# A change to a kernel

A Trainium2 kernel in raw Bass. Each change is traced through the code before it is run; then its result is given, and at the end why.

## The inputs

From the reference program:

~~~python
D_MODEL = 1024
BATCH = 1
SEQ = 256
DEPTH = 2
HEAD_DIM = 64
EPS = 1e-6
DA_HEADS = 4
DA_QK = HEAD_DIM
DA_V = 2 * HEAD_DIM
DA_WIDTH = DA_HEADS * DA_V
Q_BLOCK = 128
ROPE_THETA = 500000.0
ROT_DIM = HEAD_DIM // 4
SC_WIDTH = 256
SC_GROUPS = 4
CONV_W = 3
GLA_HEADS = 4
GLA_DK = 32
GLA_DV = 64
GLA_KW = GLA_HEADS * GLA_DK
GLA_VW = GLA_HEADS * GLA_DV
GLA_GATE_RANK = 16
GLA_GATE_TEMP = 16.0
GLA_CHUNK = 64
MIX_WIDTH = DA_WIDTH + SC_WIDTH + GLA_VW
IN_SIZES = (DA_HEADS * 2 * DA_QK, DA_HEADS * 2 * DA_QK, DA_WIDTH,
            SC_WIDTH, SC_WIDTH, SC_WIDTH,
            GLA_KW, GLA_KW, GLA_VW, GLA_VW, GLA_GATE_RANK)
IN_WIDTH = 3088
PEER_HEADS = 8
PEER_NKEYS = 128
PEER_EXPERTS = PEER_NKEYS * PEER_NKEYS
PEER_HALF = 128
PEER_QDIM = 2 * PEER_HALF
PEER_TOPK = 16
PEER_TOKEN_BLOCK = 128
GRID_W = 64
CTX_LEN = 256
N_MOD = 6
NORM_EPS = 1e-6
LN_EPS = 1e-5
A_WIDTH = 3 * D_MODEL // 4
A_HEAD_DIM = 64
A_HEADS = A_WIDTH // A_HEAD_DIM
A_RANK_W = 64
A_RANK_A = 64
def setup_inputs(seed=0):
    out = dict(first_inputs(seed))
    for name, value in second_inputs(seed + 1).items():
        if name != "x":
            out[name + "_2"] = value
    return out
def setup_inputs(seed=0):
    import zlib
    import numpy as np
    out = dict(_drawn_inputs(seed))
    spreads = {}
    factors = {'diff_norm': 2.687,
     'gla_norm': 3.771,
     'norm_ffn': 3.918,
     'l0_norm1_2': 4.778,
     'l0_w2_2': 7.631,
     'l0_a0_2': 4.387,
     'l0_lnx_g_2': 29.627,
     'l0_lnx_b_2': 29.146,
     'l0_norm2_2': 12.306,
     'l1_mod_b_2': 3.251,
     'l1_norm1_2': 8.0,
     'l1_q_norm_2': 8.0,
     'l1_k_norm_2': 8.0,
     'l1_dw_b_2': 64.0,
     'l1_cn_g_2': 64.0,
     'l1_cn_b_2': 64.0,
     'l1_norm2_2': 35.703,
     'norm_f_2': 7.949}
    for name, (base, spread) in spreads.items():
        noise = np.random.default_rng([zlib.crc32(name.encode()), seed]).standard_normal(out[name].shape)
        drawn = base * np.exp(spread * noise) if base else spread * noise
        out[name] = jnp.asarray(drawn.astype(out[name].dtype))
    for name, factor in factors.items():
        out[name] = (out[name] * factor).astype(out[name].dtype)
    return out
~~~

## The kernel

This version passes the check below. Parts that the changes do not touch are left out, as marked.

~~~python
from contextlib import ExitStack, contextmanager
from itertools import chain
import numpy as np
import concourse.bass as bass
from concourse import mybir
F32 = mybir.dt.float32
U32 = mybir.dt.uint32
I32 = mybir.dt.int32
ALU = mybir.AluOpType
ACT = mybir.ActivationFunctionType
AX_X = mybir.AxisListType.X
P = 128
# ... lines 13 to 21 left out
PK_H, PK_KEYS, PK_TOP = 8, 128, 16
# ... lines 23 to 30 left out
CH = 32
# ... lines 32 to 45 left out
    row, col = p[:, None] % CH, np.arange(CH)[None, :]
# ... lines 47 to 66 left out
    same = p[:, None] // 64 == p[None, :] // 64
# ... lines 68 to 78 left out
def stage(nc, *signals):
# ... lines 80 to 89 left out
def linker(engine, sem):
    count = [0]
# ... lines 92 to 96 left out
def view(ap, *dims, off=0):
    return bass.AP(ap.tensor, ap.offset + off, [list(ap.ap[0])] + [list(d) for d in dims])
# ... lines 99 to 102 left out
        self.ps = ps
# ... lines 104 to 113 left out
        self.chunk_of = tiles["chunk_of"]
# ... lines 115 to 121 left out
    tiles = {name: ctx.enter_context(nc.sbuf_tensor(f"c_{name}", [P, consts[name].shape[1]], F32)) for name in names}
    with stage(nc, "consts_in") as (block, consts_in):
        @block.sync
        def _(sp):
            for name in names:
                sp.dma_start(tiles[name][:], consts[name]).then_inc(consts_in, 16)
            sp.wait_ge(consts_in, 16 * len(names))
    return tiles
def setup(nc, ctx, consts):
    tiles = load_consts(nc, ctx, consts, [name for name in consts if name not in MIXER_CONSTS])
    banks = [ctx.enter_context(nc.psum_tensor(f"bank{i}", [P, 512], F32)) for i in range(8)]
    return Core(banks, tiles)
def norm_stage(nc, c, X, T, gain, H, HT, mods=(), early=()):
    per = T // max(len(mods), 1)
    with ExitStack() as s:
# ... lines 137 to 139 left out
        st = s.enter_context(nc.sbuf_tensor(f"st{_n[0]}", [P, 4, T], F32))
# ... lines 141 to 208 left out
def linear_stage(nc, c, W, n_chunks, width, lhs, T, put, rows=P, gate=None, first=None):
# ... lines 210 to 212 left out
    with ExitStack() as s:
        wb = [first if b == 0 and first is not None else s.enter_context(nc.sbuf_tensor(f"wb{_n[0]}_{b}", [P, kt, width], F32))
              for b in range(nb)]
        tmp = s.enter_context(nc.sbuf_tensor(f"gated{_n[0]}", [P, width], F32)) if gate else None
        with stage(nc, "w_in0", "w_in1", "w_free0", "w_free1", "sums0", "sums1", "banks_free0", "banks_free1", "dve_step",
# ... lines 218 to 223 left out
            def _(sp):
                load_all(sp, load, w_in, pairs, n_chunks, first)
# ... lines 226 to 247 left out
            def _(dve):
                dve.sem_inc(banks_free[0], 1)
                dve.sem_inc(banks_free[1], 1)
                def store(i, b):
                    for t in range(T):
                        dve.wait_ge(sums[b], i * T + t + 1)
                        src = c.ps[b * 4 + t][0:rows, 0:width]
                        if gate:
# ... lines 256 to 259 left out
                            src = tmp[:]
# ... lines 261 to 270 left out
def linear_t_stage(nc, c, W, n_chunks, blocks, HT, tokens, put, first=None):
# ... lines 272 to 284 left out
            def _(sp):
                load_all(sp, load, w_in, pairs, n_chunks, first)
# ... lines 287 to 329 left out
        def _(pe):
            for n, (src, dst) in enumerate(jobs):
                k = src.shape[0]
                pe.transpose(slot(n, dst.shape[0]), src, c.ident[0:k, 0:k]).then_inc(turned, 1)
        @block.scalar
        def _(act):
            for n, (src, dst) in enumerate(jobs):
                if (n // 4) % 2 == 0:
                    act.wait_ge(turned, min(n - n % 4 + 4, len(jobs)))
                    act.copy(dst, slot(n, dst.shape[0])).then_inc(act_stored, 1)
        @block.vector
        def _(dve):
            for n, (src, dst) in enumerate(jobs):
                if (n // 4) % 2 == 1:
                    dve.wait_ge(turned, min(n - n % 4 + 4, len(jobs)))
                    dve.tensor_copy(dst, slot(n, dst.shape[0])).then_inc(dve_stored, 1)
PK_CHUNK = 4
PARTS = ((0, 0, 2), (0, 2, 4), (0, 4, 8), (1, 0, 4), (1, 4, 8))
# ... lines 348 to 356 left out
        self.at = 0
# ... lines 358 to 370 left out
    for _ in range(n):
        next(steps, None)
def peer(nc, c, X, H, w_q, room, per_head, u, v, base, gate_row=None):
# ... lines 374 to 377 left out
    with ExitStack() as s:
# ... lines 379 to 388 left out
        row = room.part(SLOTS)
# ... lines 390 to 404 left out
        with stage(nc, "keys_turned", "keys_out", "projected", "queries_out", "scored", "scores_out", "step", "shifted",
# ... lines 406 to 411 left out
            def _(sp):
                for n in range(1, CHUNKS):
                    sp.dma_start(w_q_chunk(ring, n), W[:, :, n * PK_CHUNK * P:(n + 1) * PK_CHUNK * P]).then_inc(w_in[n], 16)
# ... lines 415 to 436 left out
            def _(pe):
# ... lines 438 to 453 left out
                def score(p):
                    t, first, last = PARTS[p]
# ... lines 456 to 475 left out
            def _(act):
                def queries(*heads):
                    for h in heads:
                        act.wait_ge(projected, h + 1)
                        act.copy(QT[:, 2 * h:2 * h + 2, :].rearrange("p a b -> p (a b)"), c.ps[h % 4][:]).then_inc(queries_out, 1)
                def scores(p):
                    t, first, last = PARTS[p]
# ... lines 483 to 488 left out
                def exps(p):
                    t, first, last = PARTS[p]
                    act.wait_ge(shifted, p + 1)
                    act.activation(shift[:, t, first:last], shift[:, t, first:last], ACT.Exp).then_inc(exped, 1)
# ... lines 493 to 509 left out
            def _(dve):
# ... lines 511 to 537 left out
                def search(p):
                    t, first, last = PARTS[p]
                    nh = last - first
                    hs, rows = slice(first, last), slice(2 * first, 2 * last)
                    slots, off = slice(first * PK_TOP, last * PK_TOP), first * 2 * PK_TOP
# ... lines 543 to 589 left out
                def dot(t, n):
                    m = t * SLOTS + n
                    dve.wait_ge(landed[m % RING], 16 * (m // RING + 1))
                    dve.tensor_tensor_reduce(out=ring[:, m % RING, :], in0=ring[:, m % RING, :], in1=H[:, t, :],
                                             scale=1.0, scalar=0.0, op0=ALU.mult, op1=ALU.add,
# ... lines 595 to 611 left out
                def sums(t):
                    for n in range(SLOTS):
                        m = (T + t) * SLOTS + n
                        to = acc[:, n % 2, :]
# ... lines 616 to 667 left out
            def _(sp):
                sp.dma_start(pos[:], positions).then_inc(pos_in, 16)
# ... lines 670 to 688 left out
            def _(act):
                act.wait_ge(reduced, 1)
                act.activation(ROPE[:], ang[:], ACT.Sin)
# ... lines 692 to 708 left out
        def _(act):
            act.wait_ge(mean_sq, 1)
            act.activation(st[:, 2 * n:3 * n], st[:, n:2 * n], ACT.Sqrt).then_inc(root, 1)
def first_block(nc, c, I, X, scratch, consts):
    T = 2
    with ExitStack() as fb:
# ... lines 715 to 720 left out
        with nc.Fori(0, 2) as L:
            def row(name):
                return I[name][bass.ds(L, 1)].rearrange("a d -> (a d)")
            with ExitStack() as mx:
# ... lines 725 to 732 left out
                with ExitStack() as s:
                    first = s.enter_context(nc.sbuf_tensor("w_in_first", [P, KT, IN1 // 8], F32))
# ... lines 735 to 755 left out
def differential_attention(nc, c, I, L, LC, ROPE, PR, O, MT):
    with ExitStack() as s:
# ... lines 758 to 765 left out
        SM = sb("SM", [P, 2, 2, 2 * P])
# ... lines 767 to 775 left out
            def _(sp):
                for n, name in enumerate(("lam_q1", "lam_k1", "lam_q2", "lam_k2")):
                    sp.dma_start(LV[:, n, :], bcast_row(I[name][bass.ds(L, 1)].rearrange("a d -> (a d)"), P)).then_inc(vec_in, 16)
                sp.dma_start(gain[:], bcast_row(I["diff_norm"][bass.ds(L, 1)].rearrange("a d -> (a d)"), P)).then_inc(vec_in, 16)
                sp.wait_ge(vec_in, 80)
            @block.scalar
            def _(act):
                act.wait_ge(dotted, 2)
                act.activation(lst[:, 2:4], lst[:, 0:2], ACT.Exp).then_inc(exped, 1)
# ... lines 785 to 807 left out
        with nc.Fori(0, DA_HEADS) as h:
            with stage(nc, "q_staged", "scored", "dve_step", "shifted", "exped", "a_ready", "a_turned", "at_stored", "summed") as (
# ... lines 810 to 851 left out
                def _(act):
# ... lines 853 to 857 left out
                    for b in range(2):
                        act.wait_ge(a_turned, 2 * b + 2)
                        act.copy(AT[:, b], c.ps[2 + b][:, 0:2 * P].rearrange("p (a b) -> p a b", a=2)).then_inc(at_stored, 1)
# ... lines 861 to 882 left out
def gla(nc, c, I, L, PR, OG, MT, scratch, early):
    E = GLA_DV
    S_ = 2 * P
    with ExitStack() as s:
# ... lines 887 to 904 left out
        PARTS = 8
        EP = E // PARTS
        with stage(nc, "w_in", "v_out", "gated", "neg_ready", "act_step", "soft_ready", "dve_step", "alpha_ready", "kv_ready",
# ... lines 908 to 928 left out
            def _(pool):
                for n in range(1, PARTS):
                    outer(pool, n).then_inc(kv_ready, 1)
            @block.tensor
            def _(pe):
                pe.wait_ge(w_in, 48)
                pe.matmul(c.ps[0][:, 0:S_], w2[:], LT[:], start=True, stop=True).then_inc(gated, 1)
                for n in range(PARTS):
                    pe.wait_ge(q_done, n + 1)
# ... lines 938 to 944 left out
            def _(dve):
# ... lines 946 to 954 left out
                for n in range(PARTS):
# ... lines 956 to 960 left out
                    dve.scalar_tensor_tensor(part(n), part(n), GLA_DK ** -0.5, view(GQ[:], [0, EP], [1, S_]),
                                             ALU.mult, ALU.mult).then_inc(q_done, 1)
# ... lines 963 to 966 left out
            def _(act):
# ... lines 968 to 972 left out
                act.activation(al[:, 0, :], al[:, 3, :], ACT.Exp, scale=-1.0 / 16.0).then_inc(alpha_ready, 1)
# ... lines 974 to 976 left out
            def _(sp):
                sp.dma_start(*early).then_inc(early_in, 16)
                sp.wait_ge(early_in, 16)
            @block.scalar
            def _(act):
                act.activation(sq[:].rearrange("p (t n) -> p t n", t=2), PR[:, :, COL_GR:COL_GR + 4 * E], ACT.Sigmoid).then_inc(sig, 1)
            @block.vector
            def _(dve):
                link = linker(dve, dve_step)
                dve.wait_ge(sig, 1)
                s3 = sq[:].rearrange("p (t n) -> p t n", t=2)
                link(dve.tensor_tensor(s3, s3, PR[:, :, COL_GR:COL_GR + 4 * E], ALU.mult))
                link(dve.tensor_tensor(OGb[:], OGb[:], s3, ALU.mult))
# ... lines 990 to 1003 left out
            def _(sp):
                sp.dma_start(cond[0:8, :], I["c_ctx"].rearrange("(k p) -> k p", p=P)).then_inc(cond_in, 16)
                sp.dma_start(cond[8:16, :], I["c"].rearrange("b (k p) -> (b k) p", p=P)).then_inc(cond_in, 16)
                sp.dma_start(out[:], bcast_row(bias, 2)).then_inc(bias_in, 16)
                sp.wait_ge(bias_in, 16)
            @block.scalar
            def _(act):
                act.wait_ge(cond_in, 32)
                act.activation(sil[:], cond[:], ACT.Sigmoid).then_inc(sig, 1)
            @block.vector
            def _(dve):
                dve.wait_ge(sig, 1)
                dve.tensor_tensor(sil[:], sil[:], cond[:], ALU.mult).then_inc(silu_done, 1)
# ... lines 1017 to 1022 left out
            def _(sp):
                sp.dma_start(rows_out, out[:]).then_inc(rows_stored, 16)
                sp.wait_ge(rows_stored, 16)
# ... lines 1026 to 1056 left out
                def _(sp):
                    for q in range(nq):
                        sp.dma_start(GR[:, q, :], bcast_row(mod_row(q + layer, 2), P)).then_inc(gate_in, 16)
                    sp.wait_ge(gate_in, 16 * nq)
# ... lines 1061 to 1077 left out
def rwkv_fourier(nc, c, w, HT, Z, CP, W_first, first_scope):
    S_ = 4 * P
    NB = A_BLK
    with ExitStack() as s:
# ... lines 1082 to 1084 left out
        with ExitStack() as s2:
            rows = s2.enter_context(nc.sbuf_tensor("rw_rows", [96, P], F32))
            at = {}
            with stage(nc, "rows_in") as (block, rows_in):
                @block.sync
                def _(sp):
                    r = 0
                    for name, n in (("shift_prev", 21), ("shift_next", 21), ("w0", 12), ("a0", 12), ("k_k", 6), ("k_a", 6),
                                    ("r_k", 6), ("lnx_g", 6), ("lnx_b", 6)):
                        src = w(name)
                        if len(src.shape) == 2:
                            src = src.rearrange("a b -> (a b)")
                        sp.dma_start(rows[r:r + n, :], src.rearrange("(n p) -> n p", p=P)).then_inc(rows_in, 16)
# ... lines 1098 to 1115 left out
                def _(dve):
                    link = linker(dve, dve_step)
                    link(dve.tensor_tensor(SHC[:], CP[:, 0:21], CP[:, 21:42], ALU.add))
                    link(dve.tensor_scalar(SHC[:], SHC[:], -1.0, 1.0, ALU.mult, ALU.add))
# ... lines 1120 to 1137 left out
                    def _(act):
                        for n in range(3):
                            act.wait_ge(shifted, n + 1)
                            act.copy(Z[:, bass.ds(g * 3 + n, 1), :].rearrange("p a b -> p (a b)"),
                                     t1[:, n].rearrange("p q t -> p (q t)"))
# ... lines 1143 to 1153 left out
                def _(sp):
                    sp.dma_start(W2[:], w("w2").rearrange("d r n -> (d r) n")).then_inc(w2_in, 16)
                    sp.dma_start(A2[:], w("a2").rearrange("d r n -> (d r) n")).then_inc(w2_in, 16)
                    sp.wait_ge(w2_in, 32)
# ... lines 1158 to 1172 left out
                def _(pe):
                    for b in range(NB):
                        pe.wait_ge(squared, b + 1)
                        pe.matmul(c.ps[b][:], c.ones64[:], sq[:, b, :], start=True, stop=True).then_inc(summed, 1)
                @block.scalar
                def _(act):
                    act.activation(Z[:, 18, :], Z[:, 18, :], ACT.Tanh)
                    act.activation(Z[:, 20, :], Z[:, 20, :], ACT.Sigmoid)
                    for b in range(NB):
                        act.wait_ge(summed, b + 1)
                        act.activation(sq[:, b, :], c.ps[b][:], ACT.Sqrt).then_inc(root, 1)
# ... lines 1184 to 1187 left out
def rwkv_group(nc, c, d, g, Z, KK, BON, W2, A2, CP, KAC, HB, at, OUT):
    S_ = 4 * P
    NB = A_BLK
    NC = S_ // CH
    GB = 2
    order = reverse if d else forward
    def flat(buf, n, rows=slice(0, P)):
        return buf[rows, bass.ds(n, 1), :].rearrange("p a b -> p (a b)")
    with ExitStack() as s:
        def sb(name, shape, dt=F32):
            return s.enter_context(nc.sbuf_tensor(f"g{d}_{name}", shape, dt))
        def sb_in(scope, name, shape):
            return scope.enter_context(nc.sbuf_tensor(f"g{d}_{name}", shape, F32))
        RPs = sb("RPs", [P, GB, S_])
        YPs = sb("YPs", [P, GB, S_])
        MTs = sb("MTs", [P, NC, GB, 64])
        Gs = sb("Gs", [P, NC, GB, 64])
        with ExitStack() as s2:
            def st(name, shape, dt=F32):
                return s2.enter_context(nc.sbuf_tensor(f"g{d}_{name}", shape, dt))
            AR = st("AR", [P, 2, S_])
# ... lines 1209 to 1211 left out
            tok = st("tok", [P, 4, 4, P])
            with nc.Fori(0, GB) as lb:
                b = g * GB + lb
                with ExitStack() as s3:
# ... lines 1216 to 1226 left out
                    with stage(nc, "staged", "projected", "sig_done", "dve_step", "kd_done", "summed", "cum_done", "exps") as (
                            block, staged, projected, sig_done, dve_step, kd_done, summed, cum_done, exps):
                        @block.scalar
                        def _(act):
                            act.copy(wd[:, 0, :], W2[:, bass.ds(b * P, P)]).then_inc(staged, 1)
                            act.copy(wd[:, 1, :], A2[:, bass.ds(b * P, P)]).then_inc(staged, 1)
# ... lines 1233 to 1239 left out
                            act.activation(e_neg[:], cum[:], ACT.Exp, scale=-1.0).then_inc(exps, 1)
# ... lines 1241 to 1250 left out
                        def _(dve):
# ... lines 1252 to 1278 left out
                            link(dve.tensor_tensor(forward(BK[:, 1, :]), order(kd[:]), forward(e_neg[:]), ALU.mult))
                            for n in range(2):
                                dve.tensor_tensor(BKh[:, n, :].rearrange("p (c t) -> p c t", t=CH),
                                                  BK[:, n, :].rearrange("p (c t) -> p c t", t=CH),
                                                  view(e_now[:], [CH, NC], [0, CH], off=CH - 1), ALU.mult)
                            link(dve.tensor_tensor(MTs[:, :, bass.ds(lb, 1), :].rearrange("p c a k -> p c (a k)"), view(c.eye64[:], [0, NC], [1, 64]),
                                                   view(e_now[:], [CH, NC], [0, 64], off=CH - 1), ALU.mult))
                with ExitStack() as s4:
# ... lines 1287 to 1304 stand in the diff
                            return slice(64 * g, 64 * g + 64)
                        def lines(g, first, step, count):
# ... lines 1307 to 1316 stand in the diff
                        def _(pe):
                            for g in range(2):
                                hp = side(g)
                                for t in range(4):
                                    for q in range(4):
                                        qp, tt = slice(CH * q, CH * (q + 1)), slice(t * P + CH * q, t * P + CH * (q + 1))
                                        pe.matmul(c.ps[2 + g][qp, t * CH:(t + 1) * CH], AR[hp, 0, tt], BK[hp, 0, tt],
                                                  start=True, stop=True, tile_position=(64 * g, CH * q))
                                        for n in range(2):
                                            ins = pe.matmul(c.ps[g][qp, t * P + n * 64:t * P + (n + 1) * 64], BK[hp, n, tt],
                                                            AR[hp, :, tt], start=True, stop=True, tile_position=(64 * g, CH * q))
# ... lines 1328 to 1342 stand in the diff
                                for n, src in enumerate((AR[:, 0, tt], BKh[:, 0, tt], BKh[:, 1, tt], VR[:, tt])):
                                    ins = pe.transpose(c.ps[4 + t][:, n * P:(n + 1) * P], src, c.ident[:])
                                ins.then_inc(turned, 1)
                            level(0)
                            turn(0)
                            turn(1)
                            level(1)
# ... lines 1350 to 1392 stand in the diff
                                for t in range(4):
                                    m_to, g_to = slice(t * 64, (t + 1) * 64), slice((4 + t) * 64, (5 + t) * 64)
                                    for g in range(2):
                                        pe.matmul(c.ps[4 + q][side(g), m_to], UA[qp, 4 * g + t, side(1 - g)], tok[qp, t, 1, side(g)],
                                                  start=True, stop=True, tile_position=(CH * q, 64 * g))
                                    for g in range(2):
                                        pe.matmul(c.ps[4 + q][side(g), g_to], tok[qp, t, 1, side(g)], UA[qp, 4 * g + t, side(g)],
                                                  start=True, stop=False, tile_position=(CH * q, 64 * g))
                                    for g in range(2):
                                        ins = pe.matmul(c.ps[4 + q][side(g), g_to], tok[qp, t, 2, side(g)], tok[qp, t, 3, side(g)],
                                                        start=False, stop=True, tile_position=(CH * q, 64 * g))
# ... lines 1404 to 1427 stand in the diff
                            square(1)
                            store_turned(2)
                            store_turned(3)
                            square(2)
                            act.wait_ge(tok_out, 4)
                            for g in range(2):
                                js = slice(4 * g, 4 * g + 4)
                                act.copy(BB[:, js, side(1 - g)], tok[:, :, 0, side(g)]).then_inc(b_out, 1)
# ... lines 1436 to 1444 stand in the diff
                                act.wait_ge(yr, g + 1)
# ... lines 1446 to 1473 stand in the diff
                                dve.tensor_tensor(CM[:, js, 2, :], four(c.ps[2 + g][:, 0:P]), view(c.chunk_lower[:], [0, 4], [1, CH]),
                                                  ALU.mult)
                                link(dve.tensor_tensor(SM[:, js].rearrange("p a b c -> p a (b c)"), four(c.ps[g][:]),
                                                       view(c.chunk_masks[:], [0, 4], [1, 4 * CH]), ALU.mult))
                                link(dve.tensor_tensor(CM[:, js, 0, :], SM[:, js, 0, :], view(c.chunk_half[:], [0, 4], [1, CH]),
                                                       ALU.mult))
# ... lines 1480 to 1497 stand in the diff
                            for g in range(2):
                                dve.wait_ge(ub, g + 1)
                                ua = UA[:, 4 * g:4 * g + 4, :]
                                dve.tensor_tensor(ua, ua, four(c.ps[6 + g][:]), ALU.add).then_inc(ub_out, 1)
                            dve.wait_ge(r_out, 2)
                            dve.tensor_tensor(flat(YPs, lb), flat(YPs, lb), c.ps[2][:], ALU.add)
                            dve.tensor_tensor(flat(RPs, lb), flat(RPs, lb), AR[:, 1, :], ALU.add)
                            for q in range(4):
                                dve.wait_ge(q_done, q + 1)
                                m = MTs[:, q:NC:4, bass.ds(lb, 1), :].rearrange("p c a k -> p c (a k)")
                                dve.tensor_tensor(m, m, c.ps[4 + q][:, 0:256].rearrange("p (c k) -> p c k", k=64), ALU.add)
                                gq = Gs[:, q:NC:4, bass.ds(lb, 1), :].rearrange("p c a k -> p c (a k)")
                                dve.tensor_copy(gq, c.ps[4 + q][:, 256:512].rearrange("p (c k) -> p c k", k=64))
        SS = sb("SS", [P, NC + 1, GB, 64])
        with stage(nc, "zeroed", "moved", "stepped", "read_out", "dve_step") as (
                block, zeroed, moved, stepped, read_out, dve_step):
            @block.tensor
            def _(pe):
                for n in range(NC):
                    pe.wait_ge(zeroed, 1) if n == 0 else pe.wait_ge(stepped, 2 * n)
                    for h in range(2):
                        hp = slice(64 * h, 64 * h + 64)
# ... lines 1520 to 1523 left out
                    for k in range(GB):
                        for h in range(2):
                            hp = slice(64 * h, 64 * h + 64)
# ... lines 1527 to 1530 left out
            def _(dve):
                link = linker(dve, dve_step)
                dve.memset(SS[:, 0], 0.0).then_inc(zeroed, 1)
                for n in range(NC):
                    for h in range(2):
                        hp = slice(64 * h, 64 * h + 64)
                        dve.wait_ge(moved, 2 * n + h + 1)
                        dve.tensor_tensor(SS[hp, n + 1], c.ps[2 * (n % 2) + h][hp, 0:GB * 64].rearrange("p (a b) -> p a b", a=GB),
                                          Gs[hp, n], ALU.add).then_inc(stepped, 1)
                dve.wait_ge(read_out, 1)
                for k in range(GB):
                    for h in range(2):
                        hp = slice(64 * h, 64 * h + 64)
# ... lines 1544 to 1549 left out
def rwkv_finish(nc, c, w, Z, BON, CP, at, OUT):
    S_ = 4 * P
    def flat(buf, n):
        return buf[:, bass.ds(n, 1), :].rearrange("p a b -> p (a b)")
    with ExitStack() as s:
# ... lines 1555 to 1562 left out
            def _(sp):
                sp.dma_start(G2[:], w("g2")).then_inc(g2_in, 16)
                sp.wait_ge(g2_in, 16)
        with nc.Fori(0, A_BLK // 2) as pair:
            with stage(nc, "staged", "y_ready", "mean", "sq_ready", "var", "var_ready", "root", "gated", "dve_step") as (
                    block, staged, y_ready, mean, sq_ready, var, var_ready, root, gated, dve_step):
                @block.scalar
                def _(act):
                    for i in range(2):
                        act.copy(gs[:, i], G2[:, bass.ds((pair * 2 + i) * P, P)]).then_inc(staged, 1)
                    for i in range(2):
                        act.wait_ge(var_ready, i + 1)
                        act.activation(rt[:, i], rt[:, i], ACT.Sqrt).then_inc(root, 1)
# ... lines 1576 to 1587 left out
                def _(dve):
                    link = linker(dve, dve_step)
                    for i in range(2):
                        dve.tensor_copy(y[:, i], flat(OUT, pair * 2 + i)).then_inc(y_ready, 1)
# ... lines 1592 to 1608 left out
def fourier_mix(nc, c, F, OUT):
    with ExitStack() as s:
        PQ = s.enter_context(nc.sbuf_tensor("PQ", [P, 4, 2, SEQ], F32))
        with stage(nc, "over_t", "stored", "over_c", "dve_step") as (block, over_t, stored, over_c, dve_step):
            jobs = [(q, m) for q in range(2) for m in range(2)]
# ... lines 1614 to 1626 left out
            def _(act):
                for j in range(4):
                    act.wait_ge(over_t, j + 1)
                    act.copy(PQ[:, j].rearrange("p a b -> p (a b)"), c.ps[j][:]).then_inc(stored, 1)
            @block.vector
            def _(dve):
                for j, (q, m) in enumerate(jobs):
                    dve.wait_ge(over_c, j + 1)
                    dve.tensor_copy(OUT[:, 6 + m, q * SEQ:(q + 1) * SEQ], c.ps[4 + j][:, 0:SEQ]).then_inc(dve_step, 1)
def attention_conv(nc, c, w, HT, PR, CW_columns, W_first, first_scope):
    NQ, NKV, DH = 12, 4, 64
    COLK, COLV, COLU = 768, 1024, 1280
    with ExitStack() as s:
# ... lines 1640 to 1652 left out
        with ExitStack() as s2:
# ... lines 1654 to 1658 left out
            with stage(nc, "gain_in", "copied", "copied_k") as (block, gain_in, copied, copied_k):
                @block.sync
                def _(sp):
                    sp.dma_start(qk_gain[:, 0, :], bcast_row(w("q_norm"), P)).then_inc(gain_in, 16)
                    sp.dma_start(qk_gain[:, 1, :], bcast_row(w("k_norm"), P)).then_inc(gain_in, 16)
                    sp.wait_ge(gain_in, 32)
                @block.vector
                def _(dve):
                    dve.tensor_copy(QN[:], PR[:, 2:4, 0:NQ * DH]).then_inc(copied, 1)
                @block.scalar
                def _(act):
                    act.copy(KN[:], PR[:, :, COLK:COLK + NKV * DH]).then_inc(copied_k, 1)
# ... lines 1671 to 1694 left out
        with ExitStack() as s2:
            qs = s2.enter_context(nc.sbuf_tensor("at_qs", [DH, 3, 2 * P], F32))
            SM = s2.enter_context(nc.sbuf_tensor("at_SM", [P, 6, 4 * P], F32))
            AT = s2.enter_context(nc.sbuf_tensor("at_AT", [P, 2, 4, P], F32))
            st = s2.enter_context(nc.sbuf_tensor("at_st", [P, 4, 6], F32))
            scale = DH ** -0.5
            units = [(j, b) for j in range(3) for b in range(2)]
            with nc.Fori(0, NKV) as g:
                with stage(nc, "q_staged", "scored", "dve_step", "shifted", "exped", "turned", "at_stored", "summed") as (
                        block, q_staged, scored, dve_step, shifted, exped, turned, at_stored, summed):
                    @block.tensor
                    def _(pe):
# ... lines 1707 to 1716 left out
                        for u in range(6):
# ... lines 1718 to 1722 left out
                            ins.then_inc(turned, 1)
# ... lines 1724 to 1727 left out
                    def _(act):
                        for u in range(6):
                            act.wait_ge(shifted, u + 1)
                            act.activation(SM[:, u, :], c.ps[u][:], ACT.Exp, bias=st[:, 1, u:u + 1], scale=scale,
                                           accum_out=st[:, 2, u:u + 1]).then_inc(exped, 1)
                    @block.vector
                    def _(dve):
                        link = linker(dve, dve_step)
                        dve.tensor_copy(qs[:], QT[:, bass.ds(g * 3, 3), :]).then_inc(q_staged, 1)
                        for u in range(6):
                            dve.wait_ge(scored, u + 1)
                            link(dve.tensor_reduce(st[:, 0, u:u + 1], c.ps[u][:], AX_X, ALU.max))
                            dve.tensor_scalar(st[:, 1, u:u + 1], st[:, 0, u:u + 1], -scale, None, ALU.mult).then_inc(shifted, 1)
# ... lines 1741 to 1745 left out
                        for u in range(6):
                            dve.wait_ge(turned, u + 1)
# ... lines 1748 to 1768 left out
            def _(sp):
                sp.dma_start(rows[0:TAPS, :], w("dw_w")[:, 0:P]).then_inc(rows_in, 16)
                sp.dma_start(rows2[:], w("dw_w")[:, P:2 * P]).then_inc(rows_in, 16)
                for n, name in enumerate(("dw_b", "cn_g", "cn_b")):
                    sp.dma_start(rows[TAPS + 2 * n:TAPS + 2 * n + 2, :], w(name).rearrange("(n p) -> n p", p=P)).then_inc(rows_in, 16)
                sp.wait_ge(rows_in, 80)
            @block.scalar
            def _(act):
                act.activation(Y0[:], PR[:, 2:4, COLU + 256:COLU + 512], ACT.Sigmoid).then_inc(sig, 1)
            @block.vector
            def _(dve):
                dve.memset(YT[:], 0.0).then_inc(zeroed, 1)
                dve.wait_ge(sig, 1)
                dve.tensor_tensor(Y0[:], Y0[:], PR[:, 2:4, COLU:COLU + 256], ALU.mult).then_inc(glu, 1)
# ... lines 1783 to 1827 left out
            def _(act):
                act.wait_ge(var_ready, 1)
                act.activation(rt2[:], rt2[:], ACT.Sqrt).then_inc(root, 1)
                act.wait_ge(normed, 2)
                act.activation(q2[:], acc[:], ACT.Sigmoid).then_inc(sig, 1)
# ... lines 1833 to 1839 left out
            def _(sp):
                sp.dma_start(X[:, 2:4, :], I["x"].rearrange("b (t p) d -> p (b t) d", p=P)).then_inc(x_in, 16)
                sp.dma_start(X[:, 0:2, :], I["ctx"].rearrange("b (t p) d -> p (b t) d", p=P)).then_inc(x_in, 16)
                sp.wait_ge(x_in, 32)
# ... lines 1844 to 1850 left out
            def _(sp):
                sp.dma_start(out.rearrange("b (t p) d -> p (b t) d", p=P), lat).then_inc(stored, 16)
                sp.wait_ge(stored, 16)
# ... lines 1854 to 1857 left out
    arrays, I, consts = {}, {}, {}
# ... lines 1859 to 1873 left out
~~~

## The check

Each version is built for the chip and then run in the instruction-level simulator with its race detector on. The run must end, and the outputs must be finite and agree with the reference within bounds. A version can fail by a data race, a semaphore race, a deadlock, NaN or inf, wrong values, a read of memory that it has not written, or a refusal by the build. The simulator fills memory that was never written with NaN and refuses most reads of bytes that still belong to an earlier tile. The race detector takes semaphore waits and drains, with what follows from them, as order. Queue order serves between TensorE's matmuls and transposes, except in the row-tile case below; on another engine it does not order a compute instruction's write after an earlier compute instruction's read, whatever the distance. It also counts as data races, when nothing orders them, two engines on one PSUM bank and 32-partition quadrant, reads included; two matmuls from different row tiles of one tiling mode into one bank and quadrant; and two Pool instructions in which different Q7 cores both read or both write the same 16 partitions, the cores being counted from each operand's start partition. A wait on an engine's compute instruction covers its earlier compute instructions. Most reads of SBUF or PSUM bytes last written under another tensor's name are refused, padding included.

## Change 1, to the kernel above

~~~diff
--- before.py
+++ after.py
@@ -1287,18 +1287,14 @@
                     SM = sb_in(s4, "SM", [P, 8, 4, CH])
                     CM = sb_in(s4, "CM", [P, 8, 3, CH])
                     EM = sb_in(s4, "EM", [P, 8, CH])
-                    BD = sb_in(s4, "BD", [P, 8, 2, 4, CH])
-                    EB = sb_in(s4, "EB", [P, 8, 4, CH])
-                    SB = sb_in(s4, "SB", [P, 3, 8, 4, CH])
                     BB = sb_in(s4, "BB", [P, 8, P])
                     UA = sb_in(s4, "UA", [P, 8, P])
                     LEVELS = 4
-                    with stage(nc, "products", "masked", "spread_dve", "spread_act", "e_spread", "b_spread", "r_spread",
-                               "level_done", "squares_out", "x_done", "turned", "tok_out", "b_done", "b_out", "w_done", "w_out",
+                    with stage(nc, "products", "masked", "level_done", "squares_out", "x_added",
+                               "turned", "tok_out", "b_done", "b_out", "w_done", "w_out",
                                "z_done", "z_out", "ub", "ub_out", "yr", "r_out", "q_done", "dve_step") as (
-                            block, products, masked, spread_dve, spread_act, e_spread, b_spread, r_spread,
-                            level_done, squares_out, x_done, turned, tok_out, b_done, b_out, w_done, w_out,
-                            z_done, z_out, ub, ub_out, yr, r_out, q_done, dve_step):
+                            block, products, masked, level_done, squares_out, x_added, turned, tok_out,
+                            b_done, b_out, w_done, w_out, z_done, z_out, ub, ub_out, yr, r_out, q_done, dve_step):
                         def jobs(g):
                             return [(4 * g + t, t) for t in range(4)]
                         def side(g):
@@ -1307,10 +1303,8 @@
                             return view(CM[:], [3 * CH, 4], [step * CH, count], [1, CH], off=(12 * g + first) * CH)
                         def bank_lines(g, first, step, count):
                             return view(c.ps[g][:], [P, 4], [step * CH, count], [1, CH], off=first * CH)
-                        def spread_lines(g, m, count, a):
-                            return view(BD[:], [2 * P, 4], [P, count], [1, CH], off=(8 * g + m) * P + a * CH)
-                        def weights(m):
-                            return m.rearrange("p a b -> p (a b)")
+                        def chunks(g):
+                            return [(j, t, slice(CH * q, CH * (q + 1)), q) for j, t in jobs(g) for q in range(4)]
                         def four(ap):
                             return ap.rearrange("p (a b) -> p a b", a=4)
                         @block.tensor
@@ -1328,15 +1322,22 @@
                                 ins.then_inc(products, 1)
                             def level(n):
                                 for g in range(2):
-                                    pe.wait_ge(spread_dve, 2 * n + g + 1)
-                                    pe.wait_ge(spread_act, 2 * n + g + 1)
-                                    first, last = ((0, 1), (0, 2), (1, 2), (1, 2))[n]
-                                    for j, t in jobs(g):
-                                        ins = pe.matmul(c.ps[g][:, t * P + first * CH:t * P + last * CH], weights(BD[:, j, 1]),
-                                                        CM[:, j, first:last, :], start=True, stop=True)
+                                    if n == 0:
+                                        pe.wait_ge(masked, g + 1)
+                                    else:
+                                        pe.wait_ge(squares_out, 2 * (n - 1) + g + 1)
+                                    if n >= 2:
+                                        pe.wait_ge(x_added, 2 * (n - 2) + g + 1)
+                                    for j, t, qp, q in chunks(g):
+                                        def times(bank, to, left, right):
+                                            return pe.matmul(c.ps[bank][qp, to:to + CH], CM[qp, j, left, :], CM[qp, j, right, :],
+                                                             start=True, stop=True, tile_position=(CH * q, CH * q))
+                                        if n < LEVELS - 2:
+                                            times(g, t * P, 2, 0)
                                         if n < LEVELS - 1:
-                                            ins = pe.matmul(c.ps[g][:, t * P + 2 * CH:t * P + 3 * CH], weights(BD[:, j, 0]),
-                                                            CM[:, j, 2, :], start=True, stop=True)
+                                            ins = times(g, t * P + 2 * CH, 0, 2)
+                                        if n:
+                                            ins = times(2 + g, t * CH, 2, 1)
                                     ins.then_inc(level_done, 1)
                             def turn(t):
                                 tt = slice(t * P, (t + 1) * P)
@@ -1350,43 +1351,36 @@
                             turn(2)
                             turn(3)
                             level(2)
-                            pe.wait_ge(b_spread, 1)
                             pe.wait_ge(tok_out, 4)
                             for g in range(2):
-                                for j, t in jobs(g):
-                                    ins = pe.matmul(c.ps[4 + g][:, t * 64:(t + 1) * 64], weights(SB[:, 1, j]),
-                                                    tok[:, t, 3, side(g)], start=True, stop=True)
+                                for j, t, qp, q in chunks(g):
+                                    ins = pe.matmul(c.ps[4 + g][qp, t * 64:(t + 1) * 64], SM[qp, j, 2, :],
+                                                    tok[qp, t, 3, side(g)], start=True, stop=True, tile_position=(CH * q, CH * q))
                                 ins.then_inc(b_done, 1)
                             level(3)
+                            def times(bank, g, left, right, signal):
+                                for j, t, qp, q in chunks(g):
+                                    ins = pe.matmul(c.ps[bank][qp, t * P:(t + 1) * P], left(qp, j), right[qp, j, :],
+                                                    start=True, stop=True, tile_position=(CH * q, CH * q))
+                                ins.then_inc(signal, 1)
                             for g in range(2):
-                                pe.wait_ge(spread_dve, 2 * LEVELS + g + 1)
-                                pe.wait_ge(spread_act, 2 * LEVELS + g + 1)
+                                pe.wait_ge(x_added, 5 + g)
                                 pe.wait_ge(b_out, 2 * g + 2)
-                                for j, t in jobs(g):
-                                    ins = pe.matmul(c.ps[2 + g][:, t * P:(t + 1) * P], weights(BD[:, j, 0]), BB[:, j, :],
-                                                    start=True, stop=True)
-                                ins.then_inc(w_done, 1)
-                            pe.wait_ge(e_spread, 1)
+                                times(2 + g, g, lambda qp, j: CM[qp, j, 1, :], BB, w_done)
                             for g in range(2):
                                 pe.wait_ge(w_out, g + 1)
-                                for j, t in jobs(g):
-                                    ins = pe.matmul(c.ps[4 + g][:, t * P:(t + 1) * P], weights(EB[:, j]), UA[:, j, :],
-                                                    start=True, stop=True)
-                                ins.then_inc(z_done, 1)
+                                times(4 + g, g, lambda qp, j: EM[qp, j, :], UA, z_done)
                             for g in range(2):
                                 pe.wait_ge(z_out, g + 1)
-                                for j, t in jobs(g):
-                                    ins = pe.matmul(c.ps[6 + g][:, t * P:(t + 1) * P], weights(BD[:, j, 0]), BB[:, j, :],
-                                                    start=True, stop=True)
-                                ins.then_inc(ub, 1)
-                            pe.wait_ge(r_spread, 2)
+                                times(6 + g, g, lambda qp, j: CM[qp, j, 1, :], BB, ub)
                             for g in range(2):
                                 pe.wait_ge(ub_out, g + 1)
-                                for j, t in jobs(g):
-                                    tt = slice(t * P, (t + 1) * P)
-                                    pe.matmul(c.ps[g][:, tt], UA[:, j, :], weights(SB[:, 0, j]), start=True, stop=True)
-                                    ins = pe.matmul(c.ps[2][side(g), tt], tok[:, t, 3, side(g)], weights(SB[:, 2, j]),
-                                                    start=True, stop=True)
+                                for j, t, qp, q in chunks(g):
+                                    cols = slice(t * P + CH * q, t * P + CH * (q + 1))
+                                    pe.matmul(c.ps[g][:, cols], UA[qp, j, :], SM[qp, j, 1, :], start=True, stop=True,
+                                              tile_position=(CH * q, 0))
+                                    ins = pe.matmul(c.ps[2][side(g), cols], tok[qp, t, 3, side(g)], SM[qp, j, 3, :],
+                                                    start=True, stop=True, tile_position=(CH * q, 64 * g))
                                 ins.then_inc(yr, 1)
                             for q in range(4):
                                 qp = slice(CH * q, CH * (q + 1))
@@ -1404,24 +1398,14 @@
                                 ins.then_inc(q_done, 1)
                         @block.scalar
                         def _(act):
-                            def spread(g, m, first, count):
-                                for a in (2, 3):
-                                    ins = act.activation(spread_lines(g, m, count, a), lines(g, first, 2, count), ACT.Copy,
-                                                         scale=c.chunk_of[:, a:a + 1])
-                                ins.then_inc(spread_act, 1)
                             def square(n):
-                                m, first, count = (0, 0, 2) if n < LEVELS - 2 else (1, 2, 1)
+                                first, count = (0, 2) if n < LEVELS - 2 else (2, 1)
                                 for g in range(2):
                                     act.wait_ge(level_done, 2 * n + g + 1)
                                     act.copy(lines(g, first, 2, count), bank_lines(g, first, 2, count)).then_inc(squares_out, 1)
-                                    act.wait_ge(squares_out, 2 * n + g + 1)
-                                    spread(g, m, first, count)
                             def store_turned(t):
                                 act.wait_ge(turned, t + 1)
                                 act.copy(tok[:, t], four(c.ps[4 + t][:])).then_inc(tok_out, 1)
-                            for g in range(2):
-                                act.wait_ge(masked, g + 1)
-                                spread(g, 0, 0, 2)
                             square(0)
                             store_turned(0)
                             store_turned(1)
@@ -1436,9 +1420,6 @@
                                 act.wait_ge(b_done, g + 1)
                                 act.copy(BB[:, js, side(g)], four(c.ps[4 + g][:, 0:256])).then_inc(b_out, 1)
                             for g in range(2):
-                                act.wait_ge(x_done, g + 1)
-                                spread(g, 0, 1, 1)
-                            for g in range(2):
                                 act.wait_ge(w_done, g + 1)
                                 act.copy(UA[:, 4 * g:4 * g + 4, :], four(c.ps[2 + g][:])).then_inc(w_out, 1)
                             for g in range(2):
@@ -1446,28 +1427,12 @@
                                 hp, other = side(g), side(1 - g)
                                 act.copy(flat(YPs, lb, hp), c.ps[g][hp, :])
                                 act.copy(flat(RPs, lb, hp), c.ps[g][other, :]).then_inc(r_out, 1)
-                        @block.gpsimd
-                        def _(pool):
-                            of = view(c.chunk_of[:], [0, 8], [1, 4], [0, CH])
-                            def spread(to, m, signal):
-                                src = view(SM[:], [4 * CH, 8], [0, 4], [1, CH], off=m * CH)
-                                pool.tensor_tensor(to, src, of, ALU.mult).then_inc(signal, 1)
-                            pool.wait_ge(masked, 2)
-                            spread(SB[:, 1], 2, b_spread)
-                            pool.tensor_tensor(EB[:], view(EM[:], [CH, 8], [0, 4], [1, CH]), of, ALU.mult).then_inc(e_spread, 1)
-                            spread(SB[:, 0], 1, r_spread)
-                            spread(SB[:, 2], 3, r_spread)
                         @block.vector
                         def _(dve):
                             link = linker(dve, dve_step)
-                            def spread(g, m, first, count):
-                                for a in (0, 1):
-                                    ins = dve.tensor_scalar(spread_lines(g, m, count, a), lines(g, first, 2, count),
-                                                            c.chunk_of[:, a:a + 1], None, ALU.mult)
-                                ins.then_inc(spread_dve, 1)
                             def add_x(g):
                                 x = lines(g, 1, 1, 1)
-                                return dve.tensor_tensor(x, x, bank_lines(g, 1, 1, 1), ALU.add)
+                                return dve.tensor_tensor(x, x, view(c.ps[2 + g][:], [CH, 4], [1, CH]), ALU.add)
                             for g in range(2):
                                 dve.wait_ge(products, g + 1)
                                 js = slice(4 * g, 4 * g + 4)
@@ -1480,18 +1445,10 @@
                                 dve.tensor_tensor(EM[:, js, :], SM[:, js, 0, :], CM[:, js, 0, :], ALU.subtract)
                                 dve.tensor_tensor(CM[:, js, 1, :], CM[:, js, 0, :], view(c.chunk_eye[:], [0, 4], [1, CH]),
                                                   ALU.add).then_inc(masked, 1)
-                                spread(g, 0, 0, 2)
-                            for n in range(LEVELS - 1):
+                            for n in range(1, LEVELS):
                                 for g in range(2):
-                                    dve.wait_ge(squares_out, 2 * n + g + 1)
-                                    if n:
-                                        add_x(g)
-                                    spread(g, *((0, 0, 2) if n < LEVELS - 2 else (1, 2, 1)))
-                            for g in range(2):
-                                dve.wait_ge(level_done, 2 * LEVELS - 2 + g + 1)
-                                add_x(g).then_inc(x_done, 1)
-                                dve.wait_ge(x_done, g + 1)
-                                spread(g, 0, 1, 1)
+                                    dve.wait_ge(level_done, 2 * n + g + 1)
+                                    add_x(g).then_inc(x_added, 1)
                             for g in range(2):
                                 dve.wait_ge(z_done, g + 1)
                                 dve.tensor_copy(BB[:, 4 * g:4 * g + 4, :], four(c.ps[4 + g][:])).then_inc(z_out, 1)
~~~

### Trace

1. The diff, hunk by hunk.
- Hunk 1: drops tiles BD, EB, SB; drops semaphores spread_dve, spread_act, e_spread, b_spread, r_spread, x_done; adds x_added.
- Hunk 2: drops `spread_lines` and `weights`; adds `chunks(g)`, 16 tuples (j, t, qp, q) with q innermost.
- Hunk 3: `level(n)` becomes 32×32 matmuls at `tile_position=(CH * q, CH * q)` from CM into banks g and 2+g; waits on masked, squares_out, x_added.
- Hunk 4: b_done, w_done, z_done, ub matmuls become diagonal tiles into banks 4+g, 2+g, 4+g, 6+g; yr matmuls become tiles (32q, 0) into bank g and (32q, 64g) into bank 2.
- Hunk 5: ScalarE loses its spreads, the `squares_out` self-wait and the `masked` wait.
- Hunk 6: ScalarE loses the x_done wait.
- Hunk 7: the GpSimd block goes; `add_x` reads bank 2+g.
- Hunk 8: VectorE loop becomes `wait_ge(level_done, 2 * n + g + 1)`, then `add_x(g).then_inc(x_added, 1)`, n = 1..3.

2. Counts. level_done reaches 8 (4 levels × 2). squares_out reaches 6 from square(0..2); TensorE's largest wait is n=3, g=1: 2·2+1+1 = 6. x_added reaches 6; waits are 1, 2 (n=2), 3, 4 (n=3), then 5, 6. Each semaphore has one incrementing engine. In `level`, `ins` is set for n=0 by `n < LEVELS - 1` and for n=3 by `if n`. TensorE needs tok_out 4 after level(2); ScalarE reaches store_turned(3) after square(1), which needs only level_done 4. No cycle forms.

3. Legality of the diagonal tiles. For q=2: lhsT `CM[64:96, j, left, :]` is [32,32], rhs starts at partition 64, output starts at PSUM partition 64, tile (64, 64). The Trainium skill's "TensorE: Matmul & The Clock Gate" requires the row position to match the operands' start partition and the column position the output's start partition, at 0/32/64/96. All four q satisfy that. For yr: lhsT `UA[qp, j, :]` is [32,128], output partitions 0..127, tile (32q, 0); the second is `tok[qp, t, 3, side(g)]` [32,64], output partitions 64g.., tile (32q, 64g). Positions match there too.

4. Do the diagonal tiles share a bank and quadrant across row tiles? In `level`, row tile q writes only partitions 32q..32q+31, so quadrant q of banks g and 2+g. Different q means a different quadrant; same q means the same row tile, under queue order. The first products wrote these banks from row tiles 64g with K=64; level(0) waits `masked` g+1, which follows `dve.wait_ge(products, g + 1)`. That wait orders them.

5. `start=True` clearing bits: every new matmul is start and stop in one, nothing accumulates, so cleared bits change no data.

6. Bank g between TensorE and ScalarE. square(n) reads bank g after level_done 2n+g+1. level(n+1) writes bank g after squares_out 2n+g+1. Level 3 writes only bank 2+g. `add_x` no longer reads bank g, so ScalarE is its lone reader here. Ordered both ways.

7. Bank 2+g. level(1) writes it; the earlier VectorE read `four(c.ps[2 + g][:, 0:P])` precedes the `masked` increment, already awaited at level(0). add_x(n) reads after level_done; level(n+1) writes after x_added 2(n−1)+g+1, which is that read's increment (n=1, g=0: 1). The w_done matmuls write 2+g after x_added 5+g, the n=3 read. Closed by `pe.wait_ge(x_added, 5 + g)`.

8. CM. ScalarE's square(n) overwrites lines 0 and 2 (n<2) or line 2 (n=2) of group g's j after level n for g has finished reading. VectorE writes line 1 after the same level_done. Level 1 reads line 1 as written with `masked`. Line 2 at level 3 is read after squares_out 5+g. add_x(n+1) reads what add_x(n) wrote: level_done 2(n+1)+g+1 follows TensorE's x_added wait, so the chain covers it. square(2) copies columns t·128+64.., written at level 2 by `times(g, t * P + 2 * CH, 0, 2)`. The new view `[CH, 4], [1, CH]` reads columns 0..127, written at t·32. The x operand keeps a size-1 dim; whether the builder accepts that pairing is not in the printed lines, the element counts agree at 128.

9. Removed GpSimd waits. `pool.wait_ge(masked, 2)` guarded SM and EM. TensorE now reads `SM[qp, j, 2, :]` and `EM` directly, having waited masked 2 in level(0); both writes precede that increment, and a wait on an engine's compute instruction covers its earlier compute instructions. b_done matmuls write bank 4+g after tok_out 4, the last read of the transposes. z_done writes 4+g after b_out 2g+2, awaited earlier. ub writes 6+g after tok_out 4. No gap opens from the removal.

10. Values. The old weights were block-diagonal spreads of the same CM, EM, SM lines, so each 32-block product equals the new tile: (2,0) into line 0, (0,2) into line 2, (2,1) into x, and line 1 against BB. For yr, the old rhs block put chunk q's rows into columns 32q..; the new `cols` do the same. The arithmetic is unchanged.

11. The yr loop, run by hand for g=0, t=0, j=0.
- q=0: `c.ps[0][:, 0:32]` from row tile 0, K=32, M=128: quadrants 0–3 of bank 0. Then `c.ps[2][0:64, 0:32]` from row tile 0, M=64: quadrants 0–1 of bank 2.
- q=1: `c.ps[0][:, 32:64]` from row tile 32: again quadrants 0–3 of bank 0. Then `c.ps[2][0:64, 32:64]` from row tile 32.
- q=2, q=3: row tiles 64 and 96, columns 64:96 and 96:128, the same banks and quadrants.
- Last trip, g=1, t=3, q=3: bank 1 columns 480:512 from row tile 96, after row tile 64 wrote 448:480; bank 2 partitions 64:128.

Does anything order q=0 against q=1? The only wait is `pe.wait_ge(ub_out, g + 1)` before the loop; the only increment is `ins.then_inc(yr, 1)` after all 16 trips. The two bank-0 matmuls have the same tile shape, 32×128, and different row tiles. The Trainium skill's "PSUM — Partial Sum Buffer" states that different row tiles cannot access one bank at the same time, that software must synchronise them, and that disjoint columns do not help. The interleaved bank-2 matmul is no semaphore wait or drain, and the check denies queue order across row tiles. The old code used one full K=128 matmul per t, so this pairing is new. It is a bank conflict present on every schedule, and repeated on bank 2.

12. After it. The q_done loop sends row tile q to bank 4+q, one row tile per bank. Its writes to banks 4+g follow z_out; banks 6, 7 follow ub_out 2. These stay ordered. SBUF use shrinks, so space is no concern.

13. Weighing. Counts, values and the cross-engine accesses close in steps 2 to 10. The yr loop of step 11 writes banks g and 2, each from four row tiles of one tiling mode, with no wait between them, certain on the first trip of `lb`. The operand-shape pairing in step 8 is the only open point that could come earlier, at build. The forecast is a data race, a PSUM bank conflict between `pe.matmul(c.ps[g][:, cols], ...)` at q=0 and q=1.

Verdict before the run: it fails with a data race (chance of passing: 4 in 100).

### Result

The version failed with a data race.

~~~text
PsumBankConflict: PSUM bank conflict (core 0): PE WRITE(bank0) and the earlier PE WRITE(bank0) both use PSUM bank 0, partitions 0-31, and nothing orders them: the earlier instruction is PE instruction #2054 and engine PE is only synchronized with PE instructions through #2037. PSUM collision: two Tensor Engine matmuls from different row tiles (stationary operands at SBUF partitions 0 and 32, tiling mode 32x128) write the same PSUM bank quadrant (partitions 0-127 and 0-127) without ordering. The PE array runs different row tiles of one tiling mode concurrently; on trn2 this is NRT error 1004 (PSUM_COLLISION) at 4 or more fp32 columns per matmul and silently wrong sums at 1-2 columns.
Prior Instruction I-8011 :  PE Matmult wait:S[s38_ub_out]>=1 out=[dt.float32@bank0_set:[[512, 128], [1, 32]]] in=[dt.float32@g0_SM_set+32:[[1024, 32], [1, 32]], dt.float32@g0_UA_set:[[1024, 32], [1, 128]]] start_tensor_calc=True stop_tensor_calc=True tile_size=(32, 128) tile_position=(0, 0) 
Current Instruction I-8013 :  PE Matmult out=[dt.float32@bank0_set+32:[[512, 128], [1, 32]]] in=[dt.float32@g0_SM_set+32800:[[1024, 32], [1, 32]], dt.float32@g0_UA_set+32768:[[1024, 32], [1, 128]]] start_tensor_calc=True stop_tensor_calc=True tile_size=(32, 128) tile_position=(32, 0) 
~~~

## Trying a fix

Step 11 found this fault: I-8011 and I-8013 are its q=0 and q=1 `UA` matmuls into bank 0, row tiles 0 and 32. Bank 2 needs the same cure. A wait on `yr` after each row tile's four chunks orders both without changing the layout.

~~~diff
--- before.py
+++ after.py
@@ -1376,11 +1376,14 @@
                             for g in range(2):
                                 pe.wait_ge(ub_out, g + 1)
-                                for j, t, qp, q in chunks(g):
-                                    cols = slice(t * P + CH * q, t * P + CH * (q + 1))
-                                    pe.matmul(c.ps[g][:, cols], UA[qp, j, :], SM[qp, j, 1, :], start=True, stop=True,
-                                              tile_position=(CH * q, 0))
-                                    ins = pe.matmul(c.ps[2][side(g), cols], tok[qp, t, 3, side(g)], SM[qp, j, 3, :],
-                                                    start=True, stop=True, tile_position=(CH * q, 64 * g))
-                                ins.then_inc(yr, 1)
+                                for q in range(4):
+                                    qp = slice(CH * q, CH * (q + 1))
+                                    for j, t in jobs(g):
+                                        cols = slice(t * P + CH * q, t * P + CH * (q + 1))
+                                        pe.matmul(c.ps[g][:, cols], UA[qp, j, :], SM[qp, j, 1, :], start=True, stop=True,
+                                                  tile_position=(CH * q, 0))
+                                        ins = pe.matmul(c.ps[2][side(g), cols], tok[qp, t, 3, side(g)], SM[qp, j, 3, :],
+                                                        start=True, stop=True, tile_position=(CH * q, 64 * g))
+                                    ins.then_inc(yr, 1)
+                                    pe.wait_ge(yr, 4 * g + q + 1)
                             for q in range(4):
                                 qp = slice(CH * q, CH * (q + 1))
@@ -1424,5 +1427,5 @@
                                 act.copy(UA[:, 4 * g:4 * g + 4, :], four(c.ps[2 + g][:])).then_inc(w_out, 1)
                             for g in range(2):
-                                act.wait_ge(yr, g + 1)
+                                act.wait_ge(yr, 4 * g + 4)
                                 hp, other = side(g), side(1 - g)
                                 act.copy(flat(YPs, lb, hp), c.ps[g][hp, :])
~~~

Each row tile finishes its eight matmuls before TensorE starts the next, so banks g and 2 never see two unordered row tiles. `yr` now reaches 8; TensorE waits for 1 to 8 in turn, each count already issued, and ScalarE waits for 4 and 8. Values and columns are unchanged. The risk left is a later fault that the stop hid, in the `q_done` loop or the second trip of `lb`; both look ordered. Chance of passing: 90 in 100.

The patched version passed the check.

The run confirms that waits on `yr` between row tiles clear the conflict on banks 0 to 2, though no chip ran the patched version. The patch cures the fault and keeps the split into 32-row tiles. The waits for 4 and 8 order more than the loop's banks need, since the next writes go to another bank or other quadrants.

## Why change 1 failed

The rule that decides the case is in the Trainium skill's "PSUM — Partial Sum Buffer": different row tiles may not access one PSUM bank at the same time, and software must synchronise them. Its measurements give error 1004 for two such writes of one tiling mode into one bank and 32-partition quadrant, at four or more fp32 columns per matmul. These matmuls write 32. Before the change, operands spanning all 128 partitions, `UA[:, j, :]` against `weights(SB[:, 0, j])`, left no pair of row tiles to collide.

The trace in hindsight. Step 11 decided it. Its second conflict, on bank 2, was never reported by a run, since the first one stopped the check; the patched version orders those writes with the same waits. Step 5 holds: every new matmul of the change is start and stop in one. Step 8's doubt about the `add_x` operand shapes is settled: the build accepted them. Step 2's claim of one incrementing engine per semaphore and step 7's `masked` ordering hold in the printed lines. Step 10's arithmetic agrees with the run of the patched version, whose outputs were compared and passed with the same products.

To carry over. When a full-height matmul is split into 32-row tiles, list the bank and quadrants each row tile writes. Row tiles of one tiling mode whose outputs share a quadrant need separate banks, or a semaphore wait or a drain between them, since separate columns do not keep them apart.
